# A change to a kernel

A Trainium2 kernel in raw Bass for eight cores. Each change is traced through the code before it is run; then its result is given, and at the end why.

## The inputs

From the reference program:

~~~python
D_MODEL = 2048
BATCH = 4
SEQ = 2048
DEPTH = 2
DEC_BATCH = 32
DEC_SEQ = 1
PAST_LEN = 16384
MIX_WIDTH = D_MODEL
ATTN_WIDTH = MIX_WIDTH // 2
GM_WIDTH = MIX_WIDTH - ATTN_WIDTH
HEAD_DIM = 64
N_HEADS = ATTN_WIDTH // HEAD_DIM
N_KV_HEADS = N_HEADS // 4
GQA_GROUP = N_HEADS // N_KV_HEADS
WINDOW = 128
ROPE_THETA = 10000.0
CHUNK = 128
GM_HEADS = 8
GM_HD = GM_WIDTH // GM_HEADS
D_FF = 11 * D_MODEL // 4
CONV_W = 3
KV_WIDTH = N_KV_HEADS * HEAD_DIM
IN_COLS = ATTN_WIDTH + 2 * KV_WIDTH + 2 * GM_WIDTH
EPS = 1e-6
NEG = -1e30
def setup_inputs(seed: int = 0) -> dict:
    key = jax.random.key(seed)
    ks = jax.random.split(key, 24)
    nrm = lambda k, shape, s: jax.random.normal(k, shape, dtype=jnp.float32) * s
    D = D_MODEL
    return {
        "x_prompt": nrm(ks[0], (BATCH, SEQ, D), 1.0),
        "x_sample": nrm(ks[1], (DEC_BATCH, DEC_SEQ, D), 1.0),
        "cache_k": nrm(ks[2], (DEPTH, DEC_BATCH, WINDOW, N_KV_HEADS, HEAD_DIM), 1.0),
        "cache_v": nrm(ks[3], (DEPTH, DEC_BATCH, WINDOW, N_KV_HEADS, HEAD_DIM), 1.0),
        "state_conv": nrm(ks[4], (DEPTH, DEC_BATCH, CONV_W - 1, D_FF), 1.0),
        "c_prompt": nrm(ks[5], (BATCH, D), 1.0),
        "c_sample": nrm(ks[6], (DEC_BATCH, D), 1.0),
        "w_ada": nrm(ks[7], (DEPTH, D, 6 * D), 0.3 * D ** -0.5),
        "b_ada": nrm(ks[8], (DEPTH, 6 * D), 0.02),
        "g_norm1": 1.0 + nrm(ks[9], (DEPTH, D), 0.02),
        "g_norm2": 1.0 + nrm(ks[10], (DEPTH, D), 0.02),
        "w_in": nrm(ks[11], (DEPTH, D, IN_COLS), D ** -0.5),
        "gm_gain": 1.0 + nrm(ks[12], (DEPTH, GM_WIDTH), 0.02),
        "gm_ws": nrm(ks[13], (DEPTH, GM_HEADS, CHUNK, CHUNK), CHUNK ** -0.5),
        "gm_bs": 1.0 + nrm(ks[14], (DEPTH, GM_HEADS, CHUNK), 0.02),
        "sinks": nrm(ks[15], (DEPTH, N_HEADS), 1.0),
        "w_out": nrm(ks[16], (DEPTH, MIX_WIDTH, D), MIX_WIDTH ** -0.5),
        "w_gate": nrm(ks[17], (DEPTH, D, D_FF), D ** -0.5),
        "w_up": nrm(ks[18], (DEPTH, D, D_FF), D ** -0.5),
        "conv_w": nrm(ks[19], (DEPTH, CONV_W, D_FF), CONV_W ** -0.5),
        "conv_b": nrm(ks[20], (DEPTH, D_FF), 0.02),
        "w_down": nrm(ks[21], (DEPTH, D_FF, D), D_FF ** -0.5),
        "g_final": 1.0 + nrm(ks[22], (D,), 0.02),
    }
~~~

## The kernel

This version passes the check below. Parts that the changes do not touch are left out, as marked.

~~~python
import contextlib
import numpy as np
import concourse.bass as bass
import concourse.mybir as mybir
from concourse.bass_utils import run_bass_kernel_spmd
F32 = mybir.dt.float32
BF16 = mybir.dt.bfloat16
AF = mybir.ActivationFunctionType
ALU = mybir.AluOpType
AX = mybir.AxisListType
D = 2048
NCH = 16
DFF = 5632
NFF = 44
SG = 4
# ... lines 16 to 19 left out
XW = PC - X0 + SG
PAST = 16384
EPS = 1e-6
NEG = -1e30
# ... lines 24 to 26 left out
AWAY = 3
# ... lines 28 to 80 left out
    def up(self, name, key=None, by=1):
        sem = self.sem(name)
        self.n[name] += by
        self.now[name, key] = self.n[name]
        return sem, by
    def at(self, name, key=None):
        sem = self.sem(name)
        return sem, (self.noted[name, key] if self.noted is not None else 1)
def slab_homes(noted):
    home, before = [], []
    inside = [None] * (NS + 2 * FAR)
    for s, key in enumerate(SLABS):
        l, homes = key[1], range(NS)
        if key in [("gu", 0, 0), ("gu", 1, 0)]:
            inside[NS:NS + FAR] = [s] * FAR
        elif key in [("kv", 0, 0), ("kv", 1, 0)]:
# ... lines 97 to 109 left out
def emit(nc, es, noted):
# ... lines 111 to 135 left out
    x_keep = nc.dram_tensor("x_keep", [128, NCH - AWAY, XW], F32, kind="Internal").ap()
    T = Counts(nc, es, noted)
    up, at = T.up, T.at
# ... lines 139 to 169 left out
    ident, ones, mean = tabb("ident"), tabb("ones"), tabb("mean")
    bank = [es.enter_context(nc.psum_tensor("P%d" % i, [128, 512], F32)) for i in range(8)]
    bankb = [b[:, :].bitcast(BF16) for b in bank]
    turn = [0]
    around = [8]
    busy = [("banks", None)] * 8
    at_bank = {}
    def nxt():
        b = turn[0]
        turn[0] = (b + 1) % around[0]
        return b
    home, before = slab_homes(noted)
# ... lines 182 to 199 left out
    def pe_ada(l, j):
# ... lines 201 to 204 left out
        pe.wait_ge(*at(*busy[b]))
# ... lines 206 to 212 left out
        busy[b] = ("ada_add", (l, j))
# ... lines 214 to 220 left out
    def dve_gain(l, pi):
# ... lines 222 to 224 left out
        dve.scalar_tensor_tensor(out=A5[:, 2 * l + pi, :, :], in0=modT[:, l, off:off + 16, :], scalar=1.0,
                                 in1=tab("g", (2 * pi + l) * 16, (2 * pi + l) * 16 + 16).unsqueeze(2).to_broadcast(
                                     [128, 16, 5]), op0=ALU.add, op1=ALU.mult).then_inc(*up("gain5", (l, pi)))
# ... lines 228 to 246 left out
    def norm_act_square(nm, n, c4, ready):
        a, b = TILES[nm][n]
        for name, key in ready:
            act.wait_ge(*at(name, key))
        old = prior(nm, n, 2 - c4)
        if old:
            act.wait_ge(*at("nrm_mm", old))
        act.activation(out=sq[c4 % 2][:, :, 0:b - a], in_=x_cols(nm, n, c4), func=AF.Square).then_inc(
            *up("nrm_sq", (nm, n, c4)))
    def norm_pe_mean(nm, n, c4):
        a, b = TILES[nm][n]
        if c4 == 0:
            at_bank["nrm", nm, n] = 7
            pe.wait_ge(*at(*busy[7]))
# ... lines 261 to 265 left out
        busy[7] = ("nrm_sqrt", (nm, n))
# ... lines 267 to 271 left out
    def norm_dve_root(nm, n):
        a, b = TILES[nm][n]
        dve.wait_ge(*at("nrm_sqrt", (nm, n)))
        dve.reciprocal(out=rs[n][:, 0:b - a], in_=rs[n][:, 0:b - a]).then_inc(*up("nrm_rs", (nm, n)))
    def norm_dve_step(nm, n, c4, h_free):
# ... lines 277 to 284 left out
        old = prior(nm, n, 2 - c4)
        if old:
            dve.wait_ge(*at("h_act", old))
            if TILES[old[0]][old[1]][1] == PC + SG:
                dve.wait_ge(*at("h_dve", old))
        t = tn[c4 % 2]
        dve.tensor_tensor(out=t[:, :, 0:w], in0=x_cols(nm, n, c4), in1=rs[n][:, 0:w].unsqueeze(1).to_broadcast([128, 4, w]),
                          op=ALU.mult).then_inc(*up("nrm_t", (nm, n, c4)))
        if last:
# ... lines 294 to 297 left out
            dve.tensor_tensor(out=t[:, :, p:w], in0=t[:, :, p:w], in1=A5[:, 2 * l + pi, 4 * c4:4 * c4 + 4, 1:5],
                              op=ALU.mult).then_inc(*up("nrm_ts", (nm, c4)))
# ... lines 300 to 303 left out
    def norm_dve_flag(nm):
        dve.wait_ge(*at("h_act", (nm, 0, 3)))
        dve.tensor_scalar(out=hT[:, :, hc(382):hc(384)], in0=hT[:, :, hc(382):hc(384)], scalar1=tab("flag"),
                          scalar2=None, op0=ALU.mult).then_inc(*up("h_flag", nm))
# ... lines 308 to 358 left out
    def prologue():
# ... lines 360 to 389 left out
        def dve_pair(k):
            ch, last = 2 * k, k == 7
            dve.wait_ge(*at("ada_add", (0, k)))
            dve.scalar_tensor_tensor(out=A5[:, 0, ch:ch + 2, :], in0=modT[:, 0, 16 + ch:18 + ch, :], scalar=1.0,
                                     in1=tab("g", ch, ch + 2).unsqueeze(2).to_broadcast([128, 2, 5]), op0=ALU.add,
                                     op1=ALU.mult).then_inc(*up("gain2", k))
            for n in range(nt):
# ... lines 397 to 404 left out
                src = x0[:, ch:ch + 2, :] if a < X0 else xT[:, ch:ch + 2, xc(a):xc(b)]
                if k == 0:
                    dve.wait_ge(*at("nrm_rs", (nm, n)))
                dve.tensor_tensor(out=t[:, 0:2, 0:w], in0=src, in1=rs[n][:, 0:w].unsqueeze(1).to_broadcast([128, 2, w]),
                                  op=ALU.mult).then_inc(*up("nrm_t", (nm, n, k)))
# ... lines 410 to 412 left out
                ins = dve.tensor_scalar(out=hT[:, ch + 1, hc(a):hc(a) + p], in0=t[:, 1, 0:p], scalar1=A5[:, 0, ch + 1, 0:1],
                                        scalar2=modT[:, 0, ch + 1, 0:1], op0=ALU.mult, op1=ALU.add)
                if end:
                    dve.tensor_tensor(out=t[:, 0:2, p:w], in0=t[:, 0:2, p:w], in1=A5[:, 0, ch:ch + 2, 1:5],
                                      op=ALU.mult).then_inc(*up("nrm_ts", (nm, k)))
# ... lines 418 to 455 left out
        def dve_side():
# ... lines 457 to 459 left out
            dve.tensor_scalar(out=nsk[:, :], in0=tab("sk"), scalar1=-1.0, scalar2=None, op0=ALU.mult).then_inc(*up("nsk", 0))
            dve.tensor_scalar(out=nskr[:, :], in0=tab("skr"), scalar1=-1.0, scalar2=None, op0=ALU.mult).then_inc(
# ... lines 462 to 476 left out
    def mixing_memory(l):
        groups = list(range(LAYER[l]["kb"], 11)) + ["s"]
        NG = len(groups)
        off = [8192 * FAR]
        def mem(name, shape, dt=F32):
            size = int(np.prod(shape[1:])) * (4 if dt == F32 else 2)
            t = place_away("%s_%d" % (name, l), off[0], shape, dt)
            off[0] += -(-size // 32) * 32
            return t
        M = dict(groups=groups, NG=NG, ggf=mem("ggf", [128, 1024]), ggs=mem("ggs", [SG, 1024]), gain=mem("gain_t", [128, 1024]),
                 wraw=mem("wraw", [128, 8, 128]))
        M["rows"] = off[0] // (4 * XW)
        M.update(wm=mem("wm", [128, 8, 128], BF16), junk=mem("junk", [128, 512], BF16), ssq=mem("ssq", [128, NG, 2]),
                 rstd=mem("rstd", [128, NG, 2]), wsd=mem("wsd", [SG, 8, SG], BF16),
                 Gall=mem("Gall", [128, 8, NG, 128], BF16))
        def gelu(ps, n):
            b = groups[n]
            if b == "s":
                return M["ggs"][0:SG, ps * 512:ps * 512 + 512]
            if b == 10:
                return M["ggf"][:, ps * 512:ps * 512 + 512]
            return M["Gall"][:, 4 * ps:4 * ps + 4, n, :]
        M["gelu"] = gelu
        return M
    def attention(l):
        nm = (l, 0)
        L = LAYER[l]
        kb0, qb0, o0 = L["kb"], L["qb"], L["o0"]
        qh = 128 * qb0 - 4
        NK = 11 - kb0
        kvs = list(range(kb0, 11)) + ["small"]
        qs = list(range(qb0, 11)) + ["small"]
        nq = len(qs)
        WX = PC + SG - o0
        offs = [0]
        def mem(name, shape, dt=F32):
            size = int(np.prod(shape[1:])) * (4 if dt == F32 else 2)
            t = place("%s_%d" % (name, l), offs[0], shape, dt)
            offs[0] += -(-size // 32) * 32
            return t
        KT = mem("KT", [128, 2, NK * 128], BF16)
        ksm = mem("ksm", [128, 2, 8], BF16)
        V = mem("V", [128, NK, 128], BF16)
        Vsm = mem("Vsm", [128, 128], BF16)
        kb = [mem("kb%d" % i, [128, 128], BF16) for i in range(2)]
        ta = mem("ta", [128, 512])
        tb = mem("tb", [128, 512])
        cK = mem("cK", [64, 8, 128], BF16)
        cV = mem("cV", [128, 8, 64], BF16)
        hsk = mem("hsk", [128, NCH, 8], BF16)
        hsq = mem("hsq", [128, NCH, 8], BF16)
        Qz = mem("Qz", [64, 2, 160], BF16)
        Qe = mem("Qe", [64, 2, 32], BF16)
        Ps = mem("Ps", [64, 136], BF16)
        PTs = mem("PTs", [128, 64], BF16)
        PTx = mem("PTx", [8, 64], BF16)
# ... lines 533 to 538 stand in the diff
        offs[0], o_end = o_out, offs[0]
        kf, ks_, vf, vs_ = [mem("st_" + c, [128, 128]) for c in ("kf", "ks", "vf", "vs")]
        offs[0] = o_end
        assert offs[0] <= ACTA, offs[0]
        actA = place("actA_%d" % l, ACTA, [128, 8, WX], BF16)
# ... lines 544 to 549 stand in the diff
                return b - 1
            return 10 + l + (1 if kind == "q" else 0)
        def rows(b):
            return 8 if b == "small" else 128
        def pe_kv(p, n):
            s = SLAB["kv", l, p]
            b = kvs[n]
            R = rows(b)
            q = nxt()
            at_bank["kv", p, n] = q
            if p == 0 and b != "small":
                pe_h(nm, tile_of(nm, 128 * b + 128))
            pe.wait_ge(*at(*busy[q]))
            v = slab(s, 16)
            if p == 0 and b == "small":
                pe.wait_ge(*at("h_small", l))
            cols = (lambda c: hsk[:, c, :]) if b == "small" else (lambda c: hT[:, c, hc(128 * b):hc(128 * b + 128)])
# ... lines 567 to 570 left out
            busy[q] = ("v_copy", (l, p, n))
        def pe_ktr(p, n):
            b = kvs[n]
            R = rows(b)
            q = nxt()
            at_bank["ktr", p, n] = q
            pe.wait_ge(*at("k_rope", (l, p, n)))
            pe.wait_ge(*at(*busy[q]))
            for i in range(2):
                for par in range(2):
                    ins = pe.transpose(out=bankb[q][64 * par:64 * par + 64, i * 128:i * 128 + R],
                                       in_=kb[n % 2][0:R, i * 64:(i + 1) * 64], identity=ident[0:R, 0:R])
            ins.then_inc(*up("k_tr", (l, p, n)))
            busy[q] = ("k_T", (l, p, n))
        def pe_q(p, n):
            b = qs[n]
            R = rows(b)
            q = 6 + n % 2
            at_bank["q", p, n] = q
            pe.wait_ge(*at(*busy[q]))
            cols = (lambda c: hsq[:, c, :]) if b == "small" else (lambda c: hT[:, c, hc(128 * b):hc(128 * b + 128)])
            for half in range(2):
# ... lines 593 to 599 left out
                if n == nq - 1:
                    done(s, "q_mm", (l, p, n))
            ins.then_inc(*up("q_mm", (l, p, n)))
            busy[q] = ("q_rope", (l, p, n))
        def pe_qtr(p, n):
            q = nxt()
            at_bank["qtr", p, n] = q
            pe.wait_ge(*at("q_rope", (l, p, n)))
            pe.wait_ge(*at(*busy[q]))
            src = qb[n % 2]
            if qs[n] == "small":
                for i in range(2):
                    for par in range(2):
                        for jj in range(2):
                            h = 4 * i + 2 * jj + par
                            r = i * 32 + par * 16 + jj * 8
                            ins = pe.transpose(out=bankb[q][0:64, r:r + 8], in_=src[0:8, h * 64:(h + 1) * 64],
                                               identity=ident[0:8, 0:8])
            else:
                for c in range(4):
                    ins = pe.transpose(out=bankb[q][:, c * 128:(c + 1) * 128], in_=src[:, c * 128:(c + 1) * 128],
                                       identity=ident)
            ins.then_inc(*up("q_tr", (l, p, n)))
            busy[q] = ("q_Ts" if qs[n] == "small" else "q_T", (l, p, n))
        def pe_scores(p, n):
            pe.wait_ge(*at("q_Ts" if qs[n] == "small" else "q_T", (l, p, n)))
            if qs[n] == "small":
                q = nxt()
                at_bank["s", p, n, 0] = q
                pe.wait_ge(*at("cache_in", (l, p)))
                pe.wait_ge(*at(*busy[q]))
# ... lines 631 to 636 left out
                ins = pe.matmul(bank[q][0:64, 0:136], ident[0:64, 0:64], tabb("smask")[0:64, :], start=False, stop=True)
                ins.then_inc(*up("s_mm", (l, p, n, 1)))
                busy[q] = ("exp", (l, p, n, 1))
                return
            k0 = (qs[n] - 1 - kb0) * 128
            v = 1 if qs[n] == 3 else 0
            for i in range(2):
                two = (nxt(), nxt())
                for par, q in enumerate(two):
                    at_bank["s", p, n, 2 * i + par] = q
                    pe.wait_ge(*at(*busy[q]))
                for jj in range(2):
                    for par, q in enumerate(two):
                        pe.matmul(bank[q][:, jj * 256:jj * 256 + 256], qT[64 * par:64 * par + 64, 2 * i + jj, :],
                                  KT[64 * par:64 * par + 64, i, k0:k0 + 256], start=(jj == 0), stop=False)
                for q in two:
                    ins = pe.matmul(bank[q][:, :].rearrange("p (j n) -> p j n", j=2), ident,
                                    tabb("mask", v * 256, v * 256 + 256).unsqueeze(1).to_broadcast([128, 2, 256]),
                                    start=False, stop=True)
                    busy[q] = ("exp", (l, p, n, i))
                ins.then_inc(*up("s_mm", (l, p, n, i)))
        def pe_ptr(p, n):
            if qs[n] == "small":
                q = nxt()
                at_bank["pt", p, n, 0] = q
                pe.wait_ge(*at("p_norm", (l, p, n, 1)))
                pe.wait_ge(*at(*busy[q]))
                pe.transpose(out=bankb[q][:, 0:64], in_=Ps[:, 0:128], identity=ident[0:64, 0:64])
                pe.transpose(out=bankb[q][0:8, 64:128], in_=Ps[:, 128:136], identity=ident[0:64, 0:64]).then_inc(
                    *up("p_tr", (l, p, n, 1)))
                busy[q] = ("p_T", (l, p, n, 1))
                return
# ... lines 669 to 675 stand in the diff
                        for jj in range(2):
                            k = par * 4 + kc * 2 + jj
                            ins = pe.transpose(out=bankb[q][:, k * 128:(k + 1) * 128],
                                               in_=P[i][:, par * 2 + jj, kc * 128:(kc + 1) * 128], identity=ident)
                ins.then_inc(*up("p_tr", (l, p, n, i)))
                busy[q] = ("p_Td" if i else "p_T", (l, p, n, i))
        def pe_values(p, n):
            q = nxt()
            at_bank["o", p, n] = q
            pe.wait_ge(*at(*busy[q]))
            if qs[n] == "small":
                pe.wait_ge(*at("p_T", (l, p, n, 1)))
                for i in range(2):
                    for par in range(2):
                        o = bank[q][64 * par:64 * par + 64, i * 16:i * 16 + 16].rearrange("p (j t) -> p j t", j=2)
                        r = i * 32 + par * 16
                        a = PTs[:, r:r + 16].rearrange("p (j t) -> p j t", j=2)
                        x = PTx[:, r:r + 16].rearrange("p (j t) -> p j t", j=2)
                        for k in range(4):
                            pe.matmul(o[:, :, 4 + k:5 + k], cV[:, i * 4 + k, :], a[:, :, 4 + k:5 + k], start=True, stop=False)
                            pe.matmul(o[:, :, 4 + k:5 + k], Vsm[0:8, i * 64:(i + 1) * 64], x[:, :, 4 + k:5 + k],
                                      start=False, stop=True)
                        pe.matmul(o[:, :, 0:4], V[:, 0, i * 64:(i + 1) * 64], a[:, :, 0:4], start=True, stop=False)
                        ins = pe.matmul(o[:, :, 0:4], Vsm[0:8, i * 64:(i + 1) * 64], x[:, :, 0:4], start=False, stop=True)
            else:
# ... lines 701 to 713 stand in the diff
            R = SG if b == "s" else 128
            q = nxt()
            at_bank["gv", ps, n] = q
            pe.wait_ge(*at(*busy[q]))
            g0 = hc(PC) if b == "s" else hc(128 * b)
            for half in range(2):
                s = SLAB["gv", l, ps, half]
# ... lines 721 to 726 left out
                if n == NG - 1:
                    done(s, "gv_mm", (l, ps, n))
            ins.then_inc(*up("gv_mm", (l, ps, n)))
            busy[q] = ("gv_gelu", (l, ps, n))
        def pe_side():
            around[0], turn[0] = 6, 0
            for p in range(2):
                pe_slab(SLAB["kv", l, p])
                early = 2 if l and p == 0 else 0
                for t in range(len(kvs) + 1):
                    if early and t == 6:
                        pe_q(p, 0)
                        pe_q(p, 1)
                    if t < len(kvs):
                        pe_kv(p, t)
                    if t >= 1:
# ... lines 743 to 753 stand in the diff
                        pe_gv(p, t - 3)
                    if 0 <= t - 3 < nq:
                        pe_ptr(p, t - 3)
                    if ada and 1 <= t <= 8:
                        pe_ada(0, ada[8 * p + t - 1][2])
                    if 0 <= t - 2 < nq:
                        pe_scores(p, t - 2)
            around[0] = 8
        def act_exp(p, n):
            if qs[n] == "small":
# ... lines 764 to 766 left out
                act.activation(out=Ps[:, :], in_=bank[q][0:64, 0:136], func=AF.Exp, bias=s[0:64, 1, 0:1], scale=0.125,
                               accum_out=s[0:64, 3, 0:1]).then_inc(*up("exp", (l, p, n, 1)))
# ... lines 769 to 771 left out
            for i in range(2):
# ... lines 773 to 776 left out
                elif p:
                    act.wait_ge(*at("p_tr", (l, p - 1, nq - 2, i)))
                for hh in range(4):
                    q = at_bank["s", p, n, 2 * i + hh // 2]
                    ins = act.activation(out=P[i][:, hh, :], in_=bank[q][:, (hh % 2) * 256:(hh % 2) * 256 + 256],
                                         func=AF.Exp, bias=s[:, 1, hh:hh + 1], scale=0.125, accum_out=s[:, 3, hh:hh + 1])
                ins.then_inc(*up("exp", (l, p, n, i)))
                act.wait_ge(*at("sink", (l, p, n, i)))
                act.activation(out=s[:, 4, :], in_=s[:, 2, :], func=AF.Exp).then_inc(*up("e_sink", (l, p, n, i)))
        def act_qT(p, n):
            q = at_bank["qtr", p, n]
            act.wait_ge(*at("q_tr", (l, p, n)))
            if qs[n] == "small":
# ... lines 790 to 792 left out
            act.activation(out=qT[:, :, :].rearrange("p c n -> p (c n)"), in_=bankb[q][:, 0:512], func=AF.Copy).then_inc(
                *up("q_T", (l, p, n)))
        def act_pT(p, n):
            if qs[n] == "small":
                q = at_bank["pt", p, n, 0]
                act.wait_ge(*at("p_tr", (l, p, n, 1)))
                act.activation(out=PTs[:, :], in_=bankb[q][:, 0:64], func=AF.Copy)
                act.activation(out=PTx[:, :], in_=bankb[q][0:8, 64:128], func=AF.Copy).then_inc(*up("p_T", (l, p, n, 1)))
                return
            q = at_bank["pt", p, n, 0]
            act.wait_ge(*at("p_tr", (l, p, n, 0)))
            if n:
                act.wait_ge(*at("pv_mm", (l, p, n - 1)))
            else:
                act.wait_ge(*at("kv_out", (l, p)))
# ... lines 808 to 824 stand in the diff
            b = kvs[n]
            R = rows(b)
            q = at_bank["kv", p, n]
            act.wait_ge(*at("k_rope", (l, p, n)))
            dst = Vsm[0:8, :] if b == "small" else V[:, b - kb0, :]
            if b in (10, "small"):
                f = vf if b == 10 else vs_
                act.activation(out=f[0:R, :], in_=bank[q][0:R, 128:256], func=AF.Copy).then_inc(*up("v_f32", (l, p, n)))
            act.activation(out=dst, in_=bank[q][0:R, 128:256], func=AF.Copy).then_inc(*up("v_copy", (l, p, n)))
        def act_kT(p, n):
            b = kvs[n]
            R = rows(b)
            q = at_bank["ktr", p, n]
            act.wait_ge(*at("k_tr", (l, p, n)))
            dst = ksm[:, :, :] if b == "small" else KT[:, :, (b - kb0) * 128:(b - kb0 + 1) * 128]
            act.activation(out=dst, in_=bankb[q][:, 0:256].rearrange("p (i n) -> p i n", i=2)[:, :, 0:R],
                           func=AF.Copy).then_inc(*up("k_T", (l, p, n)))
        def act_gelu(ps, n):
            R = SG if M["groups"][n] == "s" else 128
            act.wait_ge(*at("gv_mm", (l, ps, n)))
            if l and n == ps == 0:
                act.wait_ge(*at("x_kept", 2))
            src = bank[at_bank["gv", ps, n]][0:R, :]
            if M["groups"][n] not in (10, "s"):
                src = src.rearrange("p (h c) -> p h c", h=4)
            act.activation(out=M["gelu"](ps, n), in_=src, func=AF.Gelu_apprx_tanh).then_inc(*up("gv_gelu", (l, ps, n)))
        def act_side():
            if l:
                act.wait_ge(*at("keep_out", 0))
            for p in range(2):
                if p:
                    act.wait_ge(*at("pv_mm", (l, p - 1, nq - 1)))
                    act.wait_ge(*at("kv_out", (l, p - 1)))
                for t in range(len(kvs) + 1):
                    if t < len(kvs):
# ... lines 860 to 877 stand in the diff
            ns = tab("nsin", ri * 32, ri * 32 + 32)[0:R, :].unsqueeze(1).to_broadcast([R, nh, 32])
            a = ta[0:R, 0:64 * nh]
            b = tb[0:R, 0:64 * nh].rearrange("p (h a f) -> p h a f", h=nh, a=2)
            dve.tensor_tensor(out=a.rearrange("p (g f) -> p g f", f=32), in0=src.rearrange("p (g f) -> p g f", f=32),
                              in1=cb, op=ALU.mult)
            dve.tensor_tensor(out=b[:, :, 0, :], in0=x[:, :, 1, :], in1=ns, op=ALU.mult)
            dve.tensor_tensor(out=b[:, :, 1, :], in0=x[:, :, 0, :], in1=sn, op=ALU.mult).then_inc(*up("rope_t", key))
            dve.wait_ge(*at("rope_t", key))
            return dve.tensor_tensor(out=dst, in0=a, in1=tb[0:R, 0:64 * nh], op=ALU.add)
        def dve_small_h():
            dve.wait_ge(*at("h_act", (nm, len(TILES[nm]) - 1, 3)))
            dve.wait_ge(*at("h_dve", (nm, len(TILES[nm]) - 1, 3)))
            for dst, g in ((hsk, 128 * kb0 - 4), (hsq, qh)):
# ... lines 891 to 893 left out
        def dve_k(p, n):
            b = kvs[n]
            R = rows(b)
# ... lines 897 to 904 left out
            elif p:
                dve.wait_ge(*at("q_rope", (l, p - 1, nq - 1)))
            dst = kb[n % 2][0:R, :]
            if b in (10, "small"):
                f = kf if b == 10 else ks_
                if p:
                    dve.wait_ge(*at("pv_mm", (l, p - 1, nq - 1)))
# ... lines 912 to 919 left out
        def dve_q(p, n):
            b = qs[n]
            R = rows(b)
            q = at_bank["q", p, n]
            dve.wait_ge(*at("q_mm", (l, p, n)))
            if n >= 2:
                dve.wait_ge(*at("q_tr", (l, p, n - 2)))
            elif p:
                dve.wait_ge(*at("q_tr", (l, p - 1, nq - 2 + n)))
            if n:
                dve.wait_ge(*at("q_rope", (l, p, n - 1)))
            else:
# ... lines 932 to 937 stand in the diff
            src = bankb[q][0:64, 0:64].rearrange("p (i r) -> p i r", i=2)
            dve.wait_ge(*at("q_tr", (l, p, n)))
            dve.wait_ge(*at("Qz_zero", l))
            if p:
                dve.wait_ge(*at("s_mm", (l, p - 1, n, 1)))
            dve.tensor_copy(out=Qe[:, :, :], in_=src)
            s4 = bankb[q][0:64, 0:64].rearrange("p (i h t) -> p i h t", i=2, h=4)
# ... lines 945 to 949 left out
        def dve_max(p, n):
            if qs[n] == "small":
# ... lines 952 to 955 left out
                if p:
                    dve.wait_ge(*at("p_norm", (l, p - 1, n, 1)))
# ... lines 958 to 960 left out
                dve.scalar_tensor_tensor(out=s[0:64, 1, 0:1], in0=s[0:64, 0, 0:1], scalar=-0.125,
                                         in1=nskr[0:64, 2 * l + p:2 * l + p + 1], op0=ALU.mult, op1=ALU.min).then_inc(
# ... lines 963 to 967 left out
            for i in range(2):
# ... lines 969 to 972 left out
                if n or p:
                    dve.wait_ge(*at("p_norm", (l, p, n - 1, i) if n else (l, p - 1, nq - 2, i)))
                for par in range(2):
                    q = at_bank["s", p, n, 2 * i + par]
                    ins = dve.tensor_reduce(out=s[:, 0, 2 * par:2 * par + 2],
# ... lines 978 to 980 left out
                dve.scalar_tensor_tensor(out=s[:, 1, :], in0=s[:, 0, :], scalar=-0.125, in1=nsk[:, o:o + 4], op0=ALU.mult,
# ... lines 982 to 985 left out
        def dve_pnorm(p, n):
            for i in (1,) if qs[n] == "small" else range(2):
                small = qs[n] == "small"
                s = st[2] if small else st[i]
                key = (l, p, n, i)
                R, w = (64, 1) if small else (128, 4)
                dve.wait_ge(*at("exp", key))
                dve.wait_ge(*at("e_sink", key))
# ... lines 994 to 1005 stand in the diff
            q = at_bank["pt", p, n, 1]
            dve.wait_ge(*at("p_tr", (l, p, n, 1)))
            if n:
                dve.wait_ge(*at("pv_mm", (l, p, n - 1)))
            else:
                dve.wait_ge(*at("kv_out", (l, p)))
            dve.tensor_copy(out=PT[1][:, :, :].rearrange("p c n -> p (c n)"), in_=bankb[q][:, :]).then_inc(
                *up("p_Td", (l, p, n, 1)))
        def dve_gv(ps, n):
            b = M["groups"][n]
            R = SG if b == "s" else 128
            g = M["gelu"](ps, n)
            flat = b in (10, "s")
            dve.wait_ge(*at("gv_gelu", (l, ps, n)))
            if n == ps == 0:
                dve.memset(M["ssq"][:, :, :], 0.0).then_inc(*up("gv_zero", l))
# ... lines 1022 to 1030 stand in the diff
            dve.memset(Qz[:, :, :], 0.0).then_inc(*up("Qz_zero", l))
            for p in range(2):
                for t in range(len(kvs)):
                    if p == 0 and kvs[t] == "small":
                        dve_small_h()
                    dve_k(p, t)
# ... lines 1037 to 1042 stand in the diff
                        dve_pnorm(p, t - 3)
                    if t - 2 == nq - 1:
                        dve_small_q(p)
                    if 0 <= t - 3 < nq:
                        dve_pT(p, t - 3)
                    if ada and 1 <= t <= 8:
                        dve_ada(0, ada[8 * p + t - 1][2])
                    if 0 <= t - 3 < NG:
                        dve_gv(p, t - 3)
        def pool_side():
            for p in range(2):
                for key in [("kv", l, p), ("q", l, p, 0), ("q", l, p, 1), ("gv", l, p, 0), ("gv", l, p, 1)]:
                    pool_slab(SLAB[key])
                if p:
                    pool.wait_ge(*at("pv_mm", (l, p - 1, nq - 1)))
# ... lines 1058 to 1066 left out
        def sp_side():
# ... lines 1068 to 1070 left out
            sp.dma_start(out=M["wraw"][:, :, :].rearrange("p h n -> p (h n)"), in_=wsT_d[l]).then_inc(*up("gm_in", (l, 0), 16))
            sp.dma_start(out=M["gain"][:, :], in_=gain_d[l:l + 1, :].to_broadcast([128, 1024])).then_inc(*up("gm_in", l, 16))
# ... lines 1073 to 1084 left out
        return actA, qs, M
    def dve_into_x(l, gate, m, b, a, z, wait, mark):
# ... lines 1087 to 1089 left out
        ins = dve.scalar_tensor_tensor(out=xT[:, m, xc(a):xc(a) + p], in0=bank[b][:, 0:p],
                                       scalar=modT[:, l, gate + m, 0:1], in1=xT[:, m, xc(a):xc(a) + p], op0=ALU.mult,
# ... lines 1092 to 1095 left out
    def dve_samples(l, gate, wait, key, m0=0, m1=NCH):
        dve.wait_ge(*at(*wait))
        dve.tensor_tensor(out=sacc[:, m0:m1, :], in0=sacc[:, m0:m1, :], in1=modT[:, l, gate + m0:gate + m1, 1:5],
                          op=ALU.mult).then_inc(*up("x_s1", key))
# ... lines 1100 to 1102 left out
    def pe_out(l, kind, act_of, order, tiles, extra):
        seen = []
        o0 = LAYER[l]["o0"]
        for n, (j, ti) in enumerate(order):
            s = SLAB[kind, l, j]
            a, z = tiles[ti]
            if j not in seen:
                pe_slab(s)
                seen.append(j)
            v = slab(s, 8)
            for mi in range(4):
                b = nxt()
                m = 4 * j + mi
                at_bank[kind, m, ti] = b
                pe.wait_ge(*at(*busy[b]))
# ... lines 1118 to 1121 left out
                busy[b] = ("out_add", (l, kind, m, ti))
            done(s, "out_mm", (l, kind, m, ti))
            extra(n)
    def gated_mlp(l, nm2, actA, nq, M):
        L = LAYER[l]
        gb0, qb0, o0 = L["kb"], L["qb"], L["o0"]
        nh = 128 * qb0 - o0
        groups, NG = M["groups"], M["NG"]
# ... lines 1130 to 1134 left out
        wm, gain, ggf, ggs, wraw, ssq, rstd, wsd, Gall = (M[k] for k in ("wm", "gain", "ggf", "ggs", "wraw", "ssq", "rstd",
                                                                       "wsd", "Gall"))
        AHEAD = 3
        rows = AWAY + M["rows"]
# ... lines 1139 to 1143 left out
        def pe_u(h):
# ... lines 1145 to 1148 left out
            for ti, (a, z) in enumerate(tiles):
                q = nxt()
                at_bank["u", h, ti] = q
                pe.wait_ge(*at(*busy[q]))
# ... lines 1153 to 1156 left out
                busy[q] = ("u_gelu", (l, h, ti))
# ... lines 1158 to 1160 left out
        def pe_spatial(h):
            for x, blocks in enumerate(banks_s):
                q = nxt()
                at_bank["sg", h, x] = q
                pe.wait_ge(*at(*busy[q]))
# ... lines 1166 to 1179 left out
        def pe_side():
# ... lines 1181 to 1194 left out
            for p in range(2):
                pe.wait_ge(*at("o_T", (l, p, nq - 1)))
# ... lines 1197 to 1204 left out
        def act_side():
# ... lines 1206 to 1208 left out
            for h in range(8):
                if h == 1:
                    for n in (NG - 1, NG - 2):
                        R = grows(groups[n])
# ... lines 1213 to 1216 left out
                for ti, (a, z) in enumerate(tiles):
                    act.wait_ge(*at("u_mm", (l, h, ti)))
                    if h == ti == 0:
                        act.wait_ge(*at("pv_mm", (l, 1, nq - 1)))
# ... lines 1221 to 1238 left out
        def dve_side():
            dve.wait_ge(*at("gv_ssq", (l, 1, NG - 1)))
            dve.tensor_tensor(out=rstd[:, :, 0], in0=ssq[:, :, 0], in1=ssq[:, :, 1], op=ALU.add).then_inc(*up("gv_sum", l))
            dve.wait_ge(*at("gm_in", l))
            dve.tensor_tensor(out=wm[:, :, :], in0=wraw[:, :, :], in1=tabb("tri").unsqueeze(1).to_broadcast([128, 8, 128]),
                              op=ALU.mult).then_inc(*up("wm", l))
# ... lines 1245 to 1249 left out
            dve.reciprocal(out=rstd[:, :, 1], in_=rstd[:, :, 1]).then_inc(*up("gv_rstd", l))
            dve.wait_ge(*at("gv_rstd", l))
            for n in [NG - 1, NG - 2] + list(range(NG - 2)):
                b = groups[n]
                R = grows(b)
# ... lines 1255 to 1297 left out
        def sp_side():
# ... lines 1299 to 1305 left out
            for m, end, done_by in ((AWAY, rows, None), (rows, NCH, ("sg_mm", (l, 7, 2)))):
                if done_by:
                    sp.wait_ge(*at(*done_by))
                src = x_keep[:, m - AWAY:end - AWAY, xc(o0):XW] if l else x_d[:, m:end, :]
                sp.dma_start(out=xT[:, m:end, xc(o0):XW] if l else xT[:, m:end, :], in_=src).then_inc(
                    *up("x_back%d" % (m > AWAY), l, 16))
        pe_side(), act_side(), dve_side(), pool_side(), sp_side()
    def channel_mlp(l, nm2, nm_next):
        L = LAYER[l]
# ... lines 1315 to 1338 left out
        def pe_down(g, m, ti):
# ... lines 1340 to 1345 left out
            pe.wait_ge(*at(*busy[b]))
# ... lines 1347 to 1354 left out
        def pe_last(m, ti):
# ... lines 1356 to 1358 left out
            pe.wait_ge(*at(*busy[b]))
# ... lines 1360 to 1373 left out
        def pe_gate(fc, ti):
# ... lines 1375 to 1380 left out
            pe.wait_ge(*at(*busy[b]))
# ... lines 1382 to 1386 left out
        def pe_up(fc, ti):
# ... lines 1388 to 1391 left out
            pe.wait_ge(*at(*busy[b]))
# ... lines 1393 to 1424 left out
        def act_tap0(fc, ti):
# ... lines 1426 to 1431 left out
            old = c_before(fc, ti)
            if old:
                act.wait_ge(*at("glu", old))
# ... lines 1435 to 1471 left out
        def dve_glu(fc, ti):
# ... lines 1473 to 1477 left out
            dve.tensor_tensor(out=gT[(fc // 4) % 2][:, fc % 4, fw(a):fw(z)], in0=ring_c(fc, ti)[:, 0:z - a],
                              in1=bank[at_bank["up", fc, ti]][:, 0:z - a], op=ALU.mult).then_inc(*up("glu", (l, fc, ti)))
        def dve_side():
            cw = lambda t: tab("cw", l * 132 + t * 44, l * 132 + t * 44 + 44).unsqueeze(2).to_broadcast([128, NFF, SG])
            dve.wait_ge(*at("state_in", l))
            dve.tensor_tensor(out=pre[:, :, :], in0=st[:, 0, :, :], in1=cw(0), op=ALU.mult).then_inc(*up("pre", (l, 0)))
            dve.tensor_tensor(out=ptmp[:, :, :], in0=st[:, 1, :, :], in1=cw(1), op=ALU.mult).then_inc(*up("pre", (l, 1)))
# ... lines 1485 to 1521 left out
        def final_dve(n, c4):
# ... lines 1523 to 1526 left out
            dve.tensor_tensor(out=v, in0=v, in1=rs[n][:, 0:z - a].unsqueeze(1).to_broadcast([128, 4, z - a]),
                              op=ALU.mult).then_inc(*up("fin_t", (n, c4)))
# ... lines 1529 to 1569 left out
    for l in range(2):
        actA, qs, M = attention(l)
# ... lines 1572 to 1613 left out
def kernel(**inputs):
# ... lines 1615 to 1623 left out
    for s, key in enumerate(SLABS):
# ... lines 1625 to 1648 left out
    jj = np.arange(128)[:, None]; ii = np.arange(128)[None, :]
# ... lines 1650 to 1652 left out
    small = np.full((64, 136), NEG, np.float32)
# ... lines 1654 to 1665 left out
    for ci in range(8):
# ... lines 1667 to 1682 left out
        tb = table.copy()
# ... lines 1684 to 1708 left out
    R = res.results
# ... lines 1710 to 1736 left out
~~~

## The check

Each version is built for the chip and then run in the instruction-level simulator with its race detector on. The run must end, and the outputs must be finite and agree with the reference within bounds. A version can fail by a data race, a semaphore race, a deadlock, NaN or inf, wrong values, a read of memory that it has not written, or a refusal by the build. The simulator fills memory that was never written with NaN and refuses most reads of bytes that still belong to an earlier tile.

## Change 1, to the kernel above

~~~diff
--- before.py
+++ after.py
@@ -533,6 +533,7 @@
         st = [mem("st%d" % i, [128, 7, 4]) for i in range(3)]
         qb = [mem("qb%d" % i, [128, 512], BF16) for i in range(2)]
         qT = mem("qT", [128, 4, 128], BF16)
+        rden = mem("rden", [128, 2, 2, 2])
         P = [mem("Pr%d" % i, [128, 4, 256], BF16) for i in range(2)]
         o_out = offs[0]
         PT = [mem("PT%d" % i, [128, 8, 128], BF16) for i in range(2)]
@@ -544,6 +545,7 @@
         M = mixing_memory(l)
         NG = M["NG"]
         ac = lambda g: g - o0
+        O = M["junk"][:, :].rearrange("p (c r d) -> p c r d", c=4, r=2)
         ada = [("ada", 0, j) for j in range(16, 32)] if l == 0 else []
         def rope_index(kind, b):
             if b != "small":
@@ -669,7 +671,7 @@
             for i in range(2):
                 q = nxt()
                 at_bank["pt", p, n, i] = q
-                pe.wait_ge(*at("p_norm", (l, p, n, i)))
+                pe.wait_ge(*at("exp", (l, p, n, i)))
                 pe.wait_ge(*at(*busy[q]))
                 for par in range(2):
                     for kc in range(2):
@@ -701,13 +703,26 @@
                 pe.wait_ge(*at("p_T", (l, p, n, 0)))
                 pe.wait_ge(*at("p_Td", (l, p, n, 1)))
                 for i in range(2):
-                    for par in range(2):
-                        for kc in range(2):
-                            ins = pe.matmul(bank[q][64 * par:64 * par + 64, i * 256:(i + 1) * 256],
-                                            V[:, qs[n] - 1 - kb0 + kc, i * 64:(i + 1) * 64],
-                                            PT[i][:, par * 4 + kc * 2:par * 4 + kc * 2 + 2, :], start=(kc == 0),
-                                            stop=(kc == 1))
+                    for jj in range(2):
+                        for par in range(2):
+                            o = (2 * i + jj) * 128 + par * 64
+                            for kc in range(2):
+                                ins = pe.matmul(bank[q][:, o:o + 64], PT[i][:, par * 4 + kc * 2 + jj, :],
+                                                V[:, qs[n] - 1 - kb0 + kc, i * 64:(i + 1) * 64], start=(kc == 0),
+                                                stop=(kc == 1))
             ins.then_inc(*up("pv_mm", (l, p, n)))
+            busy[q] = ("o_T" if qs[n] == "small" else "o_norm", (l, p, n))
+        def pe_otr(p, n):
+            if qs[n] == "small":
+                return
+            q = nxt()
+            at_bank["ot", p, n] = q
+            pe.wait_ge(*at("o_norm", (l, p, n)))
+            pe.wait_ge(*at(*busy[q]))
+            for c in range(4):
+                ins = pe.transpose(out=bankb[q][:, c * 128:(c + 1) * 128],
+                                   in_=O[:, c, :, :].rearrange("p r d -> p (r d)"), identity=ident)
+            ins.then_inc(*up("o_tr", (l, p, n)))
             busy[q] = ("o_T", (l, p, n))
         def pe_gv(ps, n):
             b = M["groups"][n]
@@ -743,11 +758,13 @@
                         pe_ktr(p, t - 1)
                 pe.wait_ge(*at("k_T", (l, p, len(kvs) - 1)))
                 pe.wait_ge(*at("v_copy", (l, p, len(kvs) - 1)))
-                for t in range(nq + 4):
+                for t in range(nq + 5):
                     if early <= t < nq:
                         pe_q(p, t)
                     if 0 <= t - 2 < nq:
                         pe_qtr(p, t - 2)
+                    if 0 <= t - 5 < nq:
+                        pe_otr(p, t - 5)
                     if 0 <= t - 4 < nq:
                         pe_values(p, t - 4)
                     if 0 <= t - 3 < NG:
@@ -808,17 +825,18 @@
             act.activation(out=PT[0][:, :, :].rearrange("p c n -> p (c n)"), in_=bankb[q][:, :], func=AF.Copy).then_inc(
                 *up("p_T", (l, p, n, 0)))
         def act_o(p, n):
-            q = at_bank["o", p, n]
             b = qs[n]
-            act.wait_ge(*at("pv_mm", (l, p, n)))
-            src = bank[q][:, 0:512].rearrange("p (c n) -> p c n", c=4)
             if b == "small":
+                q = at_bank["o", p, n]
+                act.wait_ge(*at("pv_mm", (l, p, n)))
                 src = bank[q][:, 0:32].rearrange("p (c n) -> p c n", c=4)
                 h = 128 * qb0 - o0
                 act.activation(out=actA[:, 4 * p:4 * p + 4, 0:h], in_=src[:, :, 4 - h:4], func=AF.Copy)
                 act.activation(out=actA[:, 4 * p:4 * p + 4, ac(PC):ac(PC) + SG], in_=src[:, :, 4:8],
                                func=AF.Copy).then_inc(*up("o_T", (l, p, n)))
             else:
+                act.wait_ge(*at("o_tr", (l, p, n)))
+                src = bankb[at_bank["ot", p, n]][:, 0:512].rearrange("p (c n) -> p c n", c=4)
                 act.activation(out=actA[:, 4 * p:4 * p + 4, ac(128 * b):ac(128 * b) + 128], in_=src,
                                func=AF.Copy).then_inc(*up("o_T", (l, p, n)))
         def act_kv(p, n):
@@ -860,18 +878,23 @@
                         act_kv(p, t)
                     if t >= 1:
                         act_kT(p, t - 1)
-                for t in range(nq + 4):
+                for t in range(nq + 5):
                     if 0 <= t - 3 < nq:
                         act_exp(p, t - 3)
                     if 0 <= t - 2 < nq:
                         act_qT(p, t - 2)
-                    if 0 <= t - 4 < nq:
+                    if 0 <= t - 5 < nq and qs[t - 5] != "small":
+                        act_o(p, t - 5)
+                    if t - 4 == nq - 1:
                         act_o(p, t - 4)
                     if 0 <= t - 3 < NG:
                         act_gelu(p, t - 3)
                     if 0 <= t - 3 < nq:
                         act_pT(p, t - 3)
+        roped, summed = [], []
         def dve_rope(key, src, dst, nh, R, ri):
+            if summed:
+                dve.wait_ge(*at(*summed[-1]))
             x = src.rearrange("p (h a f) -> p h a f", h=nh, a=2)
             cb = tab("cos", ri * 32, ri * 32 + 32)[0:R, :].unsqueeze(1).to_broadcast([R, 2 * nh, 32])
             sn = tab("sin", ri * 32, ri * 32 + 32)[0:R, :].unsqueeze(1).to_broadcast([R, nh, 32])
@@ -932,6 +955,7 @@
                 dve.wait_ge(*at("k_rope", (l, p, len(kvs) - 1)))
             dve_rope((l, "q", p, n), bank[q][0:R, :], qb[n % 2][0:R, :], 8, R, rope_index("q", b)).then_inc(
                 *up("q_rope", (l, p, n)))
+            roped.append(("q_rope", (l, p, n)))
         def dve_small_q(p):
             n = nq - 1
             q = at_bank["qtr", p, n]
@@ -994,12 +1018,28 @@
                 dve.tensor_tensor(out=s[0:R, 5, 0:w], in0=s[0:R, 3, 0:w], in1=s[0:R, 4, 0:w], op=ALU.add).then_inc(
                     *up("den", key))
                 dve.wait_ge(*at("den", key))
-                dve.reciprocal(out=s[0:R, 6, 0:w], in_=s[0:R, 5, 0:w]).then_inc(*up("rden", key))
-                dve.wait_ge(*at("rden", key))
-                for hh in range(w):
-                    part = Ps[:, :] if small else P[i][:, hh, :]
-                    ins = dve.tensor_scalar(out=part, in0=part, scalar1=s[0:R, 6, hh:hh + 1], scalar2=None, op0=ALU.mult)
-                ins.then_inc(*up("p_norm", key))
+                if small:
+                    dve.reciprocal(out=s[0:R, 6, 0:w], in_=s[0:R, 5, 0:w]).then_inc(*up("rden", key))
+                    dve.wait_ge(*at("rden", key))
+                    dve.tensor_scalar(out=Ps[:, :], in0=Ps[:, :], scalar1=s[0:R, 6, 0:1], scalar2=None,
+                                      op0=ALU.mult).then_inc(*up("p_norm", key))
+                else:
+                    dve.reciprocal(out=rden[:, i, :, :].rearrange("p j r -> p r j"),
+                                   in_=s[:, 5, :].rearrange("p (r j) -> p r j", r=2)).then_inc(*up("p_norm", key))
+        def dve_o(p, n):
+            if qs[n] == "small":
+                return
+            q = at_bank["o", p, n]
+            dve.wait_ge(*at("pv_mm", (l, p, n)))
+            dve.wait_ge(*at("p_norm", (l, p, n, 1)))
+            old = o_before(p, n)
+            if old:
+                dve.wait_ge(*at("o_tr", (l, *old)))
+            dve.tensor_tensor(out=O[:, :, :, :], in0=bank[q][:, 0:512].rearrange("p (c r d) -> p c r d", c=4, r=2),
+                              in1=rden[:, :, :, :].rearrange("p i j r -> p (i j) r").unsqueeze(3).to_broadcast(
+                                  [128, 4, 2, 64]), op=ALU.mult).then_inc(*up("o_norm", (l, p, n)))
+        def o_before(p, n):
+            return (p, n - 1) if n else (p - 1, nq - 2) if p else None
         def dve_pT(p, n):
             if qs[n] == "small":
                 return
@@ -1022,9 +1062,11 @@
                 dve.wait_ge(*at("gv_zero", l))
             else:
                 dve.wait_ge(*at("gv_ssq", (l, ps, n - 1) if n else (l, ps - 1, NG - 1)))
-            o = M["junk"][0:R, :] if flat else M["junk"][0:R, :].rearrange("p (h c) -> p h c", h=4)
+            dve.wait_ge(*at(*roped[-1]))
+            o = tb[0:R, :] if flat else tb[0:R, :].rearrange("p (h c) -> p h c", h=4)
             dve.scalar_tensor_tensor(out=o, in0=g, scalar=1.0, in1=g, op0=ALU.mult, op1=ALU.mult,
                                      accum_out=M["ssq"][0:R, n, ps:ps + 1]).then_inc(*up("gv_ssq", (l, ps, n)))
+            summed.append(("gv_ssq", (l, ps, n)))
         def dve_side():
             if l:
                 dve.wait_ge(*at("keep_out", 0))
@@ -1037,6 +1079,8 @@
                 for t in range(nq + 4):
                     if 0 <= t - 3 < nq:
                         dve_max(p, t - 3)
+                    if 0 <= t - 4 < nq:
+                        dve_o(p, t - 4)
                     if 0 <= t - 1 < nq:
                         dve_q(p, t - 1)
                     if 0 <= t - 3 < nq:
~~~

### Trace

1. Hunks in order.
 - `rden` [128,2,2,2] F32, 32 bytes, placed before `o_out`.
 - `O`: a view of `M["junk"]` as [128,4,2,64] BF16.
 - `pe_ptr`: the wait on `p_norm` becomes a wait on `exp`.
 - `pe_values`: `PT` becomes stationary and `V` moving; the bank is released by `o_norm`. New `pe_otr` with semaphore `o_tr`.
 - PE and ACT loops run to `nq + 5`; `act_o` reads the `ot` bank.
 - `dve_rope` waits on `summed[-1]`; `dve_q` fills `roped`.
 - `dve_pnorm` writes `rden`; new `dve_o`.
 - `dve_gv` writes `tb` instead of `junk`, with a wait on `roped[-1]`.
 - `dve_side` calls `dve_o(p, t - 4)` after `dve_max`.

2. Layout of the product. `pe_ptr` puts P head `par*2+jj`, key half kc, at `k = par*4 + kc*2 + jj`; `pe_values` takes `PT[i][:, par * 4 + kc * 2 + jj, :]`, the same slot. With keys on partitions, the matmul gives [query, 64] at `o = (2i+jj)*128 + par*64`: i=0,jj=0,par=0 gives 0; i=0,jj=1,par=1 gives 192; the last gives 448..511. That fills one 2 KiB bank. Transposing 128-column block c=2i+jj puts par*64+d on partitions, which is the old layout (`64 * par`, `i * 256` plus jj*128). The eight accumulation groups run one after another, and each `start` clears bits only, not data, as the Trainium skill's PSUM page states, so finished groups survive. Values agree.

3. Scale. `s[:, 5, :]` is indexed hh = par*2+jj and viewed as (r j); the output view `p j r -> p r j` stores it at rden[i, j, r]. `dve_o` reads (i j) as c and r as par, then broadcasts over 64. This matches the `c r d` view of the bank. One PSUM input and one SBUF input is legal for VectorE; BF16 output goes to SBUF. P unnormalised is exp of a value at or below zero, so BF16 holds it well.

4. Is P read before it is complete? ACT alone now writes P[i]; `exp` is raised by the last of four activations. `act_exp` for the next n is held back by `p_tr`, visible for p as `("p_tr", (l, p - 1, nq - 2, i))`; the n>0 arm is on left-out lines that the change does not touch. DVE no longer writes P, so its dropped order costs nothing there. For st[i], `dve_max` still waits on `p_norm`, now raised by the reciprocal, the last DVE reader of row 5. The small path keeps `p_norm` for `Ps`.

5. Is `rden` rewritten while `dve_o(n-1)` reads it? At t=n+3 the DVE order is `dve_max(n)`, `dve_o(n-1)`, `dve_q(n+2)`, `dve_pnorm(n)`. Before the reciprocal stands `dve.wait_ge(*at("den", key))`, raised by an add issued after `dve_o(n-1)` on a queue the skill calls strict FIFO. The passing rope relies on the same rule, since only its third product raises `rope_t`. The trip n=nq-2, with no rope between, is covered by `den` as well. The read side waits on `p_norm (l,p,n,1)`, later than i=0's write.

6. O. Writer `dve_o(n)` waits on `o_tr` of `o_before`: n=0,p=1 gives (0, nq-2), the last non-small block. Reader `pe_otr` waits on `o_norm`. First write at p=0: t=4, after `dve_gv(0,0)` at t=3, which waited on `gv_gelu`; so O takes over those bytes no earlier than `junk` did. `junk` lies beyond `M["rows"]`, and those rows return only after `sg_mm (l,7,2)`, a PE event after every `pe_otr`.

7. tb. Rope writes and reads it; `dve_gv` now writes it in F32, [R,512], which fits. At p=0,t=3, `dve_q(2)` has filled `roped`; gv waits on that add. The next rope waits on `summed[-1]`, including `dve_k` at p=1, which sees the last gv of p=0. gv against gv keeps the `gv_ssq` chain.

8. Does tb now live too long? The last gv at p=1 runs at DVE t=NG+2, and may finish after `pv_mm (l,1,nq-1)`, the wait that `act_side` of `gated_mlp` makes before its first u activation. If that output covers tb, ACT could race it. The DVE side there waits on `gv_ssq (l,1,NG-1)` and raises `gv_sum`; `rstd[:, :, 1]` is then inverted in place. What ACT does first, lines 1206 to 1208, and the placement, among lines 1130 to 1134, are left out, so the overlap is not shown. No printed line shows a conflict. `rden`'s last read is safe: `values(nq-1)` follows `otr(nq-2)`, which waited on `o_norm(nq-2)`.

9. Deadlock over six banks. A middle step allocates qtr, otr, val, gv, pt0, pt1, s0..s3. Six back: qtr waits on p_T(t-4), otr on p_Td(t-4), val and gv on exp(t-3,0), pt0 and pt1 on exp(t-3,1), all reached without PE's step t. s0 waits on q_T(t-2), s1 on o_T(t-5), s2 on o_norm(t-4), s3 on gv_gelu(t-3). `dve_o(t-4)` needs pv_mm of this step (already issued), o_tr(t-5) (issued earlier in the step), and stands right after `dve_max(t-3)`, which needs only step t-1's scores. ACT's `act_o(t-5)` precedes gelu and needs only otr. With ada inserted, s0..s3 move to otr, val, gv, pt0, and ada takes qtr's bank: the last needs p_T(t-3), still independent of scores(t-2). At t=4 of p=0, without otr and without ada, s2 waits on val, `o_norm(0)`, with `old` None. No cycle.

10. Tail. t=nq+3: PE does otr(nq-2), then values(small); ACT does `act_o(nq-2)`, then `act_o(nq-1)`. So `o_T (l,p,nq-1)`, on which `gated_mlp` waits, remains the highest o_T count and covers every actA write. t=nq+4: otr(small) returns at once and ACT skips small. The small bank is released by `o_T`, the others by `o_norm`; each matches its reader.

11. Space: `rden` adds 32 bytes under `assert offs[0] <= ACTA`; ACTA is on left-out lines and the total cannot be formed. Staging `st_*` is placed from `o_out`, still exactly over PT[0] (2048 bytes), and both move together.

12. Weighing. No certain fault appears: values, order and banks all agree. The riskiest new access is gv's write into `tb`, closed within attention by `dve.wait_ge(*at(*roped[-1]))` and the `summed` wait; its end of life against the next phase rests on unprinted lines. The forecast is a pass, with a data race as the leading residual risk.

Verdict before the run: it passes the check (chance of passing: 84 in 100).

### Result

The version passed the check. It also gave the right result on a Trainium2 chip.

## Why change 1 passed

A near version deadlocked:

~~~text
DeadlockException: Deadlock detected!
simulate(): machine quiescent with 5 timeline(s) still parked — deadlock:
  Core 0: DVE waits for PE, PE waits for ACT, ACT waits for DVE.
  Core 0: DVE is stuck at I-5089 (EventSemaphore, just before kernel.py:1038): pv_mm (Sem145) is 1 and must be >= 2. PE I-1842 (Matmult, kernel.py:710) would add 1, but comes 18 instructions after I-1824, where PE is stuck; 36 more instructions would add to it.
[cut]
~~~

From that version to this one:

~~~diff
--- before.py
+++ after.py
@@ -1078,8 +1078,8 @@
                     dve_k(p, t)
                 for t in range(nq + 4):
+                    if 0 <= t - 3 < nq:
+                        dve_max(p, t - 3)
                     if 0 <= t - 4 < nq:
                         dve_o(p, t - 4)
-                    if 0 <= t - 3 < nq:
-                        dve_max(p, t - 3)
                     if 0 <= t - 1 < nq:
                         dve_q(p, t - 1)
~~~

The tightest place is the ring of six banks that `nxt()` deals out during mixing. Step t takes banks in the order qtr, otr, values, gv, two for `pe_ptr`, four for scores. Six allocations before `pe_values(p, t - 4)` lies the first score bank of block t-3, so its `pe.wait_ge(*at(*busy[q]))` needs `exp`, and `act_exp` needs `dve_max(p, t - 3)`. The line that keeps this open is `dve_max(p, t - 3)`, issued before `dve_o(p, t - 4)`: it needs only the previous step's scores.

The near version reverses those two. At t=5 DVE parks in `dve_o` for block 1, at `pv_mm` "is 1 and must be >= 2". PE cannot issue that product, ACT cannot run `exp` of block 2, and `dve_max` of block 2 stands behind the parked wait. That is the printed ring DVE, PE, ACT. At t=4 there is no otr, so block 0's product drew a bank whose release did not need the `exp` of block 1, the one that stands behind that wait; hence the count of 1. PE's stop is likely the bank wait: three waits and sixteen matmuls put the last matmul 18 instructions after the first wait.

The rule comes from the code: a strictly ordered queue must not wait for a product whose bank is released by work queued behind that wait.

The trace in hindsight. The forecast was right. Step 9 decided it: it counted six banks back, found "val and gv on exp(t-3,0)", and noted that `dve_o` "stands right after `dve_max(t-3)`, which needs only step t-1's scores". The near run confirms that chain.



Step 9's variant "with ada inserted" assumed that `pe_ada` draws from `nxt()`, which is on left-out lines. Steps 4, 8 and 11 also met left-out lines. The run settles the doubt of step 8 about `tb` reaching into the next phase, as far as the simulator's race detector goes, and the space doubt of step 11. The chip's right result is a separate confirmation.

To carry over. When a change adds a vector step that waits for a product of the current pipeline step, count back round the bank ring to what releases that product's bank, and check that this release does not depend on work queued behind the new wait on the same engine.
